# A change to a kernel

A Trainium2 kernel in Tile for eight cores. Each change is traced through the code before it is run; then its result is given, and at the end why.

## The inputs

From the reference program:

~~~python
D_MODEL = 1024
BATCH = 1
SEQ = 1024
DEPTH = 2
HEAD_DIM = 64
N_A_LAYERS = DEPTH // 2
N_B_LAYERS = DEPTH - N_A_LAYERS
MEM_LEN = 256
MEM_HEADS = 4
MEM_W = MEM_HEADS * HEAD_DIM
CONV_W = D_MODEL - MEM_W
CONV_K = 31
NSA_HEADS = (D_MODEL - MEM_W) // HEAD_DIM
NSA_W = NSA_HEADS * HEAD_DIM
NSA_KV_GROUPS = 2
HEADS_PER_GROUP = NSA_HEADS // NSA_KV_GROUPS
CMP_L = 32
CMP_STRIDE = 16
CMP_HID = 256
SEL_L = 64
N_SEL = 16
WIN = 512
Q_BLOCK = 128
D_FF = 4 * D_MODEL
KV_W = 6 * NSA_KV_GROUPS * HEAD_DIM
A_IN_W = 2 * CONV_W + MEM_W
B_IN_W = NSA_W + MEM_W + 3 * NSA_HEADS
kernel_name = 'yoco_conformer_nsa_hybrid'
~~~

The reference program's inputs, by name, type and shape, before any split over the cores:

~~~text
x: bfloat16 [1, 1024, 1024]
mem: bfloat16 [1, 256, 1024]
norm_mix_g: bfloat16 [2, 1024]
norm_mlp_g: bfloat16 [2, 1024]
mem_norm_g: bfloat16 [1024]
w_mem_kv: bfloat16 [2, 1024, 512]
mem_q_norm_g: bfloat16 [2, 64]
mem_k_norm_g: bfloat16 [2, 64]
w_out: bfloat16 [2, 1024, 1024]
w_mlp_in: bfloat16 [2, 1024, 4096]
w_mlp_out: bfloat16 [2, 4096, 1024]
a_w_in: bfloat16 [1, 1024, 1792]
a_b_glu: bfloat16 [1, 1536]
a_dw: bfloat16 [1, 31, 768]
a_dw_b: bfloat16 [1, 768]
a_ln_g: bfloat16 [1, 768]
a_ln_b: bfloat16 [1, 768]
b_w_in: bfloat16 [1, 1024, 1060]
b_gate_b: bfloat16 [1, 36]
b_q_norm_g: bfloat16 [1, 64]
kv_norm_g: bfloat16 [1024]
w_kv: bfloat16 [1024, 768]
k_norm_g: bfloat16 [3, 64]
cmp_pe_k: bfloat16 [32, 64]
cmp_pe_v: bfloat16 [32, 64]
cmp_w1_k: bfloat16 [2048, 256]
cmp_w2_k: bfloat16 [256, 64]
cmp_w1_v: bfloat16 [2048, 256]
cmp_w2_v: bfloat16 [256, 64]
~~~

## The kernel

This version passes the check below. Parts that the changes do not touch are left out, as marked.

~~~python
import numpy as np
import ml_dtypes
from concourse import mybir
import concourse.bass as bass
F32 = mybir.dt.float32
BF = mybir.dt.bfloat16
F16 = mybir.dt.float16
I32 = mybir.dt.int32
AF = mybir.ActivationFunctionType
ALU = mybir.AluOpType
AX = mybir.AxisListType
ALL = [list(range(8))]
NEG = -1.0e30
PAD = -60000.0
def input_shard_spec():
    return {}
def _tables():
    bf = ml_dtypes.bfloat16
    q = np.arange(128)
    causal = np.where(q[None, :] <= q[:, None], 0.0, NEG)
    far = np.where(q[None, :] > q[:, None], 0.0, NEG)
    n = np.arange(64)
    t = np.arange(1024)
    cm = np.where((n[None, :] * 16 + 31 <= t[:, None]) & (n[None, :] < 63), 0.0, NEG)
    cm = cm.reshape(8, 128, 64)
    cmt = np.zeros((8, 128, 128))
    cmt[:, :64, :] = cm.transpose(0, 2, 1)
    percore = np.concatenate([cm, cmt], axis=2)
    par = np.zeros((128, 2, 64))
    for p in range(2):
# ... lines 31 to 42 left out
def kernel(tc, ins, outs):
    nc = tc.nc
    V, S, G, T = nc.vector, nc.scalar, nc.gpsimd, nc.tensor
# ... lines 46 to 53 left out
    with es:
# ... lines 55 to 57 left out
        def big(shape=(128, 2, 512), dt=F32, name="pbig"):
            return pp.tile(list(shape), dt, tag="big", bufs=2, name=name)
        def small(shape=(128, 512), dt=F32, name="psm"):
            return pp.tile(list(shape), dt, tag="sm", bufs=3, name=name)
        def outp(shape=(128, 6, 65), dt=F32, name="po"):
            return pp.tile(list(shape), dt, tag="po", bufs=1, name=name)
        def slot(shape, dt, name):
            return cp.tile(list(shape), dt, tag="r8", bufs=13, name=name)
        def ring(shape, name):
            return slot(shape, BF, name)
        pid = nc.sync.partition_id()
        E = mybir.EngineType
        es.enter_context(tc.manual_schedule(engines={E.PE, E.Activation, E.DVE, E.Pool, E.SP}))
        def drain(*gens):
            for g in gens:
                for _ in g:
                    pass
        def weave(main, side, rate):
            acc = 0.0
            for _ in main:
                acc += rate
                while acc >= 1.0:
                    acc -= 1.0
                    next(side, None)
        x = ins["x"]
        dma = nc.sync.dma_start
        dw_rows = wk.tile([31, 768], BF, tag="q16", name="dw_rows")
        dma(out=dw_rows[:], in_=ins["a_dw"][0, :, :])
        cb = cp.tile([128, 128 * 6], BF, name="cb")
# ... lines 87 to 91 left out
        hb = cp.tile([128, 384], F16, name="hb")
        dma(out=hb[:], in_=d_h[:, :])
        id16, ones16, par16 = hb[:, 0:128], hb[:, 128:256], hb[:, 256:384]
        xm = cp.tile([128, 1024], BF, tag="xm", name="xm")
        dma(out=xm[:], in_=x[0, bass.ds(pid * 128, 128), :])
        xh = cp.tile([32, 1024], BF, tag="mixT", name="xh")
        dma(out=xh[:], in_=x[0, bass.ds((pid * 128 + 992) % 1024, 32), :])
        gb = {}
        def load_g(name, ap):
            t = cp.tile([128, 1024], BF, tag="gb", bufs=2, name="g_" + name)
            dma(out=t[:], in_=ap.partition_broadcast(128))
            gb[name] = t
        load_g("mix0", ins["norm_mix_g"][0, :])
        pv_rows = cp.tile([30, 128], BF, name="pv_rows")
# ... lines 106 to 112 left out
        fl = cp.tile([128, 8], F32, name="fl")
        dma(out=fl[:], in_=d_fl[bass.ds(pid, 1), :, :].rearrange("o p f -> (o p) f"))
        dwb = wk.tile([1, 768], BF, tag="ctmp", bufs=1, name="dwb")
        dma(out=dwb[:], in_=ins["a_dw_b"][0:1, :])
        a_w = ins["a_w_in"][0, :, :].rearrange("(k p) n -> p k n", p=128)
        g_rows = cp.tile([34, 128], BF, name="g_rows")
# ... lines 119 to 123 left out
        k_rows = cp.tile([4, 64], BF, name="k_rows")
# ... lines 125 to 128 left out
        awq = cp.tile([128, 8, 256], BF, tag="r4", bufs=3, name="awq")
        dma(out=awq[:], in_=a_w[:, :, 1536:1792])
        memx = cp.tile([128, 2, 1024], BF, tag="r4", bufs=3, name="memx")
        dma(out=memx[:], in_=ins["mem"][0, :, :].rearrange("(a p) d -> p a d", p=128))
        load_g("mem", ins["mem_norm_g"][:])
        gh = cp.tile([128, 2, 64], BF, name="gh")
# ... lines 135 to 137 left out
        def load_wmk(l):
            w = slot([128, 8, 512], BF, f"wmk{l}")
            dma(out=w[:], in_=ins["w_mem_kv"][l, :, :].rearrange("(k p) n -> p k n", p=128))
            wmk.append(w)
# ... lines 142 to 149 left out
        def touch(w):
            if gate[0] is not None:
                G.tensor_copy(w[0:1, 0, 0:1], gate[0])
        def load_wout(l):
            v = ins["w_out"][l, :, :].rearrange("(k p) n -> p k n", p=128)
            us = []
            for i in range(2):
                w = ring([128, 4, 1024], f"wo{l}_{i}")
                if i == 0:
                    touch(w)
                dma(out=w[:], in_=v[:, 4 * i : 4 * i + 4, :])
                us.append(w)
            return us
        def load_mlp(l):
            vi = ins["w_mlp_in"][l, :, :].rearrange("(k p) n -> p k n", p=128)
            vo = ins["w_mlp_out"][l, :, :].rearrange("(f p) n -> p f n", p=128)
            wi, wo = [], []
            for i in range(8):
                w = ring([128, 8, 512], f"wi{l}_{i}")
                dma(out=w[:], in_=vi[:, :, i * 512 : (i + 1) * 512])
                wi.append(w)
            for i in range(8):
                w = ring([128, 16, 256], f"wp{l}_{i}")
                dma(out=w[:], in_=vo[:, (i % 2) * 16 : (i % 2 + 1) * 16, (i // 2) * 256 : (i // 2 + 1) * 256])
                wo.append(w)
            return wi, wo
        wo0 = load_wout(0)
        mlp0 = load_mlp(0)
        mhalf = cp.tile([128, 1], F32, name="mhalf")
        V.memset(mhalf[:], -0.5)
        def rsqrt(dst, src, eps):
            p, n = src.shape
            ve = wk.tile([128, 16], F32, tag="ve", bufs=2, name="ve")
            V.tensor_scalar(out=ve[0:p, 0:n], in0=src, scalar1=eps, scalar2=None, op0=ALU.add)
            G.tensor_tensor(out=dst, in0=ve[0:p, 0:n], in1=mhalf[0:p, :].to_broadcast([p, n]), op=ALU.pow)
        def sumsq(src, dst):
            p, n = src.shape
            jk = wk.tile([128, 1024], BF, tag="junk", bufs=2, name="jk")
            S.activation(jk[0:p, 0:n], src, AF.Square, scale=0.03125, accum_out=dst)
        def rms_of(ss):
            rs = wk.tile([128, 1], F32, tag="rs", bufs=4, name="rs")
            rsqrt(rs[0 : ss.shape[0], :], ss, 1e-6)
            return rs
        def sum_tile(n=1):
            return wk.tile([128, 4], F32, tag="ss", bufs=4, name="ss")
        def norm_split(src, rs, g):
            h32 = cp.tile([128, 1024], F32, tag="xres", bufs=2, name="h32")
            V.scalar_tensor_tensor(out=h32[:], in0=src, scalar=rs[:, :], in1=g[:, :], op0=ALU.mult, op1=ALU.mult)
            hi = wk.tile([128, 1024], F16, tag="h16", bufs=2, name="hi")
            S.copy(hi[:], h32[:])
            lo = wk.tile([128, 1024], F16, tag="junk", bufs=2, name="lo")
            G.tensor_tensor(out=lo[:], in0=h32[:], in1=hi[:], op=ALU.subtract)
            return hi, lo
        def headnorm(src3, nh, gap, out3, out_lo=None, sq=None):
            fold = len(src3.shape) == 4
            view = (lambda t: t.rearrange("p (a b) d -> p a b d", a=src3.shape[1])) if fold else (lambda t: t)
            if sq is None:
                sq = wk.tile([128, 4, 64], F32, tag="hsq", bufs=2, name="hsq")
            S.activation(view(sq[:, 0:nh, :]), src3, AF.Square, scale=0.125)
            ss = wk.tile([128, 16], F32, tag="hss", bufs=2, name="hss")
            V.tensor_reduce(out=ss[:, 0:nh], in_=sq[:, 0:nh, :], axis=AX.X, op=ALU.add)
            rs = wk.tile([128, 16], F32, tag="hrs", bufs=3, name="hrs")
# ... lines 212 to 218 left out
            tmp = wk.tile([128, 4, 64], F32, tag="htmp", bufs=2, name="htmp")
# ... lines 220 to 228 left out
        def normed(xin, rs):
            xn = wk.tile([128, 1024], F16, tag="h16", bufs=2, name="xn")
            V.tensor_scalar(out=xn[:, 0:512], in0=xin[:, 0:512], scalar1=rs[:], scalar2=None, op0=ALU.mult)
            S.activation(xn[:, 512:1024], xin[:, 512:1024], AF.Copy, scale=rs[:])
            pts = []
            for b in range(2):
                pt = small([128, 4, 128], F16, "ptn")
                for k in range(4):
                    T.transpose(pt[:, k, :], xn[:, (4 * b + k) * 128 : (4 * b + k + 1) * 128], id16)
                pts.append(pt)
            return pts
        def with_gain(pts, dst, gc):
            V.tensor_tensor(out=dst[:, 0:4, :], in0=pts[0][:], in1=gc[:, 0:4].unsqueeze(2).to_broadcast([128, 4, 128]), op=ALU.mult)
            for k in range(4):
                S.activation(dst[:, 4 + k, :], pts[1][:, k, :], AF.Copy, scale=gc[:, 4 + k : 5 + k])
        def transpose8(h, p):
            pt = small([128, 8, 128], F16, "ptr")
            for k in range(8):
                T.transpose(pt[:, k, 0:p], h[0:p, k * 128 : (k + 1) * 128], id16[0:p, 0:p])
            return pt
        def warm(n):
            pw = big((128, 2, 512), F32, "pw")
            for _ in range(n):
                T.matmul(pw[:, 0, :], idb, cb[:, 0:512], start=True, stop=True, skip_group_check=True)
        km0 = cp.tile([128, 4, 256], F16, tag="km", name="km0")
        vm0 = cp.tile([128, 2, 4, 65], F16, tag="vm", name="vm0")
        kd0 = cp.tile([128, 4, 256], F16, tag="km0", name="kd0")
# ... lines 256 to 261 left out
        dwT = cp.tile([128, 6, 31], F32, name="dwT")
        V.tensor_scalar(out=dwT[:], in0=dwt[:, :, 0:31], scalar1=0.5, scalar2=None, op0=ALU.mult)
# ... lines 264 to 289 left out
        h_h = wk.tile([128, 1024], F16, tag="h16", bufs=2, name="h_h")
        V.scalar_tensor_tensor(out=h_h[0:32, :], in0=xh[:], scalar=rs_h[0:32, :], in1=gb["mix0"][0:32, :], op0=ALU.mult, op1=ALU.mult)
        hT = cp.tile([128, 8, 160], F16, tag="hTt", bufs=2, name="hT")
        hTl = cp.tile([128, 8, 128], F16, tag="hTt", bufs=2, name="hTl")
        pt = transpose8(h_m, 128)
        V.tensor_copy(hT[:, 0:4, 32:160], pt[:, 0:4, :])
        S.copy(hT[:, 4:8, 32:160], pt[:, 4:8, :])
        pt = transpose8(h_h, 32)
        V.tensor_copy(hT[:, :, 0:32], pt[:, :, 0:32])
        next(bd[2])
        drain(bd[0])
        pvt = small([128, 256], BF, "pvt")
        T.transpose(pvt[:, 0:30], pv_rows[:, :], idb[0:30, 0:30])
        T.transpose(pvt[:, 32:66], g_rows[0:34, :], idb[0:34, 0:34])
        T.transpose(pvt[0:64, 66:70], k_rows[:, :], idb[0:4, 0:4])
        pv = cp.tile([128, 30], F32, name="pv")
        V.tensor_copy(pv[:], pvt[:, 0:30])
        gT = cp.tile([128, 4, 8], F32, name="gT")
        V.tensor_copy(gT[:].rearrange("p a b -> p (a b)"), pvt[:, 32:64])
        gk = cp.tile([128, 6], F32, name="gk")
        V.tensor_copy(gk[:, 0:2], pvt[:, 64:66])
        V.tensor_copy(gk[0:64, 2:6], pvt[0:64, 66:70])
        V.tensor_scalar(out=gk[:, 0:1], in0=gk[:, 0:1], scalar1=gk[:, 1:2], scalar2=0.125, op0=ALU.mult, op1=ALU.mult)
        for i in (2, 4):
            V.tensor_scalar(out=gk[0:64, i : i + 1], in0=gk[0:64, i : i + 1], scalar1=gk[0:64, i + 1 : i + 2], scalar2=0.125, op0=ALU.mult, op1=ALU.mult)
        bgh = cp.tile([128, 6], F32, name="bgh")
        V.tensor_scalar(out=bgh[:], in0=pv[:, 6:12], scalar1=0.5, scalar2=None, op0=ALU.mult)
        lnp = cp.tile([128, 12], F32, name="lnp")
        V.tensor_scalar(out=lnp[:], in0=pv[:, 18:30], scalar1=0.5, scalar2=None, op0=ALU.mult)
        mixT = cp.tile([128, 8, 128], F16, tag="mixT", name="mixT0")
        gm = cp.tile([128, 1, 64], F32, name="gm")
        V.tensor_tensor(out=gm[:], in0=gh[:, 0:1, :], in1=gh[:, 1:2, :], op=ALU.mult)
        V.tensor_scalar(out=gm[:], in0=gm[:], scalar1=0.125, scalar2=None, op0=ALU.mult)
        vT = cp.tile([128, 6, 160], F16, tag="v2", name="vT")
        pcv = big((128, 2, 512), F32, "pcv")
        pcf = pcv[:].rearrange("p a b -> p (a b)")
        bst = wk.tile([128, 3, 6], F32, tag="bst", name="bst")
        def proj(j):
            ub = small([128, 2, 160], F32, "ub")
            for b in range(2):
                for k in range(8):
                    T.matmul(ub[:, b, :], aw[j // 2][:, k, b, (j % 2) * 128 : (j % 2 + 1) * 128], hT[:, k, :], start=(b == 0 and k == 0), stop=(k == 7), skip_group_check=True)
            ua = wk.tile([128, 160], F16, tag="ua", bufs=2, name="ua")
            S.activation(ua[:], ub[:, 0, :], AF.Identity, bias=pv[:, j : j + 1])
            th = wk.tile([128, 160], F32, tag="th", bufs=2, name="th")
            S.activation(th[:], ub[:, 1, :], AF.Tanh, bias=bgh[:, j : j + 1], scale=0.5)
            V.scalar_tensor_tensor(out=vT[:, j, :], in0=th[:], scalar=1.0, in1=ua[:], op0=ALU.add, op1=ALU.mult)
            V.tensor_scalar(out=vT[:, j, 0:32], in0=vT[:, j, 0:32], scalar1=fl[:, 0:1], scalar2=None, op0=ALU.mult)
        def conv(j):
            for k in range(31):
                T.matmul(pcf[:, j * 128 : (j + 1) * 128], vT[:, j, 2 + k : 130 + k], dgs[j][:, k, :], start=False, stop=(k == 30 and j in (3, 5)), skip_group_check=True)
            if j % 2 == 1:
                V.bn_stats(out=bst[:, j // 2, :], in_=pcf[:, (j - 1) * 128 : (j + 1) * 128])
        memT = cp.tile([128, 8, 256], F16, tag="r4", bufs=3, name="memT")
        memTl = cp.tile([128, 8, 256], F16, tag="r4", bufs=3, name="memTl")
# ... lines 345 to 349 left out
        pt = transpose8(h_ml, 128)
        S.copy(hTl[:], pt[:])
        pair = [norm_split(memx[:, a, :], rs_a[a], gb["mem"]) for a in range(2)]
        for i, dst in enumerate((memT, memTl)):
            for a in range(2):
                pt = transpose8(pair[a][i], 128)
                V.tensor_copy(dst[:, 0:4, a * 128 : (a + 1) * 128], pt[:, 0:4, :])
                S.copy(dst[:, 4:8, a * 128 : (a + 1) * 128], pt[:, 4:8, :])
            if i == 0:
                proj(0)
# ... lines 360 to 364 left out
                qm0 = wk.tile([128, 4, 2, 64], F16, tag="qm0", name="qm0")
                drain(headnorm(pq[:].rearrange("p (h d) -> p h d", h=4), 4, None, qm0[:, :, 0, :], qm0[:, :, 1, :]))
        next(bd[3])
        next(bd[3])
# ... lines 369 to 371 left out
        wkvB = cp.tile([128, 8, 256], BF, tag="r4", bufs=3, name="wkvB")
        wbs = [slot([128, 8, 512], BF, f"wb{i}") for i in range(2)]
        wbg = cp.tile([128, 8, 36], BF, name="wbg")
# ... lines 375 to 379 left out
        gateb = cp.tile([128, 36], BF, name="gateb")
        dma(out=gateb[:], in_=ins["b_gate_b"][0, :].partition_broadcast(128))
        pc_t = cp.tile([128, 192], BF, name="pc_t")
# ... lines 383 to 385 left out
        for nm_ in ("k", "v"):
# ... lines 387 to 389 left out
            w = cp.tile([128, 2, 64], BF, name="w2" + nm_)
            dma(out=w[:], in_=ins["cmp_w2_" + nm_][:, :].rearrange("(k p) n -> p k n", p=128))
            w2.append(w)
        pe_rows = cp.tile([16, 2, 128], BF, name="pe_rows")
# ... lines 394 to 396 left out
        def mem_kv0():
            pms = []
            for a in range(2):
# ... lines 400 to 403 left out
                for k in range(8):
                    T.matmul(pm[:, 0:256], memTl[:, k, asl], wmk[0][:, k, 0:256], start=False, stop=(k == 7), skip_group_check=True)
                S.copy(vm0[:, a, :, 0:64], pm[:, 256:512].rearrange("p (h d) -> p h d", h=4))
                kn = wk.tile([128, 4, 3, 64], F16, tag="kn0", bufs=1, name="kn0")
                hn = headnorm(pm[:, 0:256].rearrange("p (h d) -> p h d", h=4), 4, gm[:, 0, :], kn[:, :, 0, :], kn[:, :, 2, :])
                next(hn)
                yield
                drain(hn)
                V.tensor_copy(kn[:, :, 1, :], kn[:, :, 0, :])
                yield
# ... lines 414 to 417 left out
                V.tensor_copy(kd0[:, :, asl], pk[:, 0, :, :])
                S.copy(km0[0:64, :, asl], pk[0:64, 1, :, :])
                yield
            Kmem.append((kd0, km0))
            Vmem.append(vm0)
        def mem_kv1(km, vm):
            kn = wk.tile([128, 8, 64], F16, tag="kn", bufs=1, name="kn")
# ... lines 425 to 431 left out
            sq = cp.tile([128, 8, 64], F32, tag="r4", bufs=3, name="hsqm")
            hn = headnorm(pm[:, :, 0:256].rearrange("p a (h d) -> p a h d", h=4), 8, None, kn[:], None, sq[:])
            next(hn)
            yield
            drain(hn)
            yield
            S.copy(vm[:, :, :, 0:64], pm[:, :, 256:512].rearrange("p a (h d) -> p a h d", h=4))
            for a in range(2):
                pk = small([128, 4, 128], F16, "pk")
# ... lines 441 to 444 left out
        def query_copy(qt, h0, nh):
            qa = wk.tile([128, 6, 128], F16, tag="qa", bufs=2, name="qa")
            G.tensor_copy(qa[:, 0:nh, :], qt[:, h0 : h0 + nh, :])
            return qa
        def with_max(qa, nh, m):
            nm = wk.tile([128, 6], F16, tag="nm", bufs=3, name="nm")
            V.tensor_scalar(out=nm[:, 0:nh], in0=m[:, 0:nh], scalar1=PAD, scalar2=-1.0, op0=ALU.max, op1=ALU.mult)
            per = (nh + 1) // 2
            for b in range(2):
                pr = small([128, 512], F32, "pr")
                for i in range(per):
                    T.matmul(pr[64:65, i * 128 : (i + 1) * 128], nm[:, b * per + i : b * per + i + 1], id16, start=True, stop=True)
                S.copy(qa[64:65, b * per : (b + 1) * per, :].rearrange("p h q -> p (h q)"), pr[64:65, 0 : per * 128])
            return per
        def weighted(nh, qa, per, tiles, k_of, v_of, mask_of, np_, done, out=outp):
            po = out()
            pts = []
            def scores(kt):
                st = big((128, 2, 512), F32, "st")
                mk = mask_of(kt)
                for b in range(2):
                    o = st[0:np_, b, 0 : per * 128]
                    k_of(kt, b, o, qa, mk is None)
                    if mk is not None:
                        T.matmul(o, idb[0:np_, 0:np_], mk.unsqueeze(1).to_broadcast([np_, per, 128]), start=False, stop=True)
                pt = wk.tile([128, 2, 384], F16, tag="pt", bufs=3, name="pt")
                S.activation(pt[0:np_, :, 0 : per * 128], st[0:np_, :, 0 : per * 128], AF.Exp)
                pts.append(pt)
            def values(kt):
                for h in range(nh):
                    T.matmul(
                        po[:, h, :],
                        pts[kt][0:np_, h // per, (h % per) * 128 : (h % per + 1) * 128],
                        v_of(kt, h),
                        start=(kt == 0 and h == 0),
                        stop=(kt == tiles - 1),
                        skip_group_check=True,
                    )
# ... lines 483 to 492 left out
        def recip_sum(po, nh):
            rc = wk.tile([128, 6], F32, tag="rc", bufs=3, name="rc")
            V.tensor_scalar(out=rc[:, 0:nh], in0=po[:, 0:nh, 64], scalar1=1e-30, scalar2=None, op0=ALU.max)
            V.reciprocal(out=rc[:, 0:nh], in_=rc[:, 0:nh])
            return rc
        def mem_attention(l, qts, out3):
            pairs = list(zip(Kmem[l], qts))
            last = len(pairs) - 1
            m = wk.tile([128, 6], F32, tag="m6", bufs=3, name="m6")
# ... lines 502 to 512 left out
            def k_of(kt, b, o, qa, stop):
                for h in range(2):
                    for i, (kt_, q) in enumerate(pairs):
                        T.matmul(o[:, h * 128 : (h + 1) * 128], kt_[:, 2 * b + h, kt * 128 : (kt + 1) * 128], q[:, 2 * b + h, :], start=(i == 0), stop=(i == last))
            def done(po):
                rc = recip_sum(po, 4)
                V.tensor_tensor(out=out3, in0=po[:, 0:4, 0:64], in1=rc[:, 0:4].unsqueeze(2).to_broadcast([128, 4, 64]), op=ALU.mult)
            yield from weighted(4, qa, per, 2, k_of, lambda kt, h: Vmem[l][:, kt, h, :], lambda kt: None, 128, done)
        def mem_branch0():
# ... lines 522 to 524 left out
            qt0 = cp.tile([128, 4, 128], F16, name="qt0")
            V.tensor_copy(qt0[:], pqt[:])
            qth = cp.tile([128, 4, 128], F16, tag="qtm", name="qth")
            G.memset(qth[64:128, :, :], 0.0)
            S.copy(qth[0:64, :, :], pqt[0:64, :, :])
            yield
            yield from mem_kv0()
            mo = wk.tile([128, 4, 64], F16, tag="kk", name="mo")
# ... lines 533 to 547 left out
        next(bd[3])
        drain(bd[2])
        drain(bd[1])
        next(mb)
        proj(4)
# ... lines 553 to 577 left out
        conv(5)
        drain(mb)
        mv_ = wk.tile([128, 2], F32, tag="mv", name="mv_")
        V.bn_aggr(out=mv_[:], in_=bst[:].rearrange("p a b -> p (a b)"))
        rl = wk.tile([128, 1], F32, tag="rl", name="rl")
        rsqrt(rl[:], mv_[:, 1:2], 1e-5)
        nb = wk.tile([128, 1], F32, tag="nb", name="nb")
        V.scalar_tensor_tensor(out=nb[:], in0=mv_[:, 0:1], scalar=-1.0, in1=rl[:], op0=ALU.mult, op1=ALU.mult)
        yn = wk.tile([128, 768], F16, tag="h16", bufs=2, name="yn")
        V.tensor_scalar(out=yn[:, 0:512], in0=pcf[:, 0:512], scalar1=mv_[:, 0:1], scalar2=rl[:], op0=ALU.subtract, op1=ALU.mult)
        S.activation(yn[:, 512:768], pcf[:, 512:768], AF.Identity, bias=nb[:], scale=rl[:])
        yy = wk.tile([128, 6, 128], F16, tag="yy", bufs=1, name="yy")
        ty = wk.tile([128, 6, 128], F16, tag="ty", bufs=1, name="ty")
# ... lines 591 to 599 left out
        for i in range(2):
            sl = slice(3 * i, 3 * i + 3)
            S.activation(ty[:, sl, :], yy[:, sl, :], AF.Tanh)
            V.scalar_tensor_tensor(out=mixT[:, sl, :], in0=ty[:, sl, :], scalar=1.0, in1=yy[:, sl, :], op0=ALU.add, op1=ALU.mult)
        def out_proj(wo, xin, xo, early, late):
            ss = sum_tile()
            px = big((128, 2, 512), F32, "px")
            def mm(b, k, first, last):
                mT, kk_ = k
                T.matmul(px[:, b, :], mT, wo[kk_ // 4][:, kk_ % 4, b * 512 : (b + 1) * 512], start=first, stop=last)
            for n, k in enumerate(early):
                for b in range(2):
                    mm(b, k, n == 0, False)
# ... lines 613 to 621 left out
        x1 = cp.tile([128, 1024], F32, tag="xres", bufs=2, name="x1")
# ... lines 623 to 625 left out
        def mlp(l, xin, rs, g, wi, wo, finish, between, chunks):
            hm = cp.tile([128, 8, 128], F16, tag="hTt", bufs=2, name="hm")
            with_gain(normed(xin, rs), hm, g)
            hid = cp.tile([128, 32, 128], F16, tag="hk", name=f"hid{l}")
            for u in range(8):
                ph = small([128, 4, 128], F32, "ph")
                for f in range(4):
                    for k in range(8):
                        T.matmul(ph[:, f, :], wi[u][:, k, f * 128 : (f + 1) * 128], hm[:, k, :], start=(k == 0), stop=(k == 7))
                r_ = wk.tile([128, 4, 128], F16, tag="relu", bufs=2, name="relu")
                S.activation(r_[:], ph[:], AF.Relu)
                V.tensor_tensor(out=hid[:, 4 * u : 4 * u + 4, :], in0=r_[:], in1=r_[:], op=ALU.mult)
            between()
            for c, (c0, c1) in enumerate(chunks):
                px = small([128, 256], F32, "pmo")
                q = c0 // 256
                for f in range(32):
                    T.matmul(px[:, 0 : c1 - c0], hid[:, f, :], wo[2 * q + f // 16][:, f % 16, c0 - q * 256 : c1 - q * 256], start=(f == 0), stop=(f == 31))
                finish(c, slice(c0, c1), px[:, 0 : c1 - c0])
        x2 = cp.tile([128, 1024], F32, tag="xres", bufs=2, name="x2")
        s2_ = sum_tile()
        def fin0(c, cs, px):
            V.tensor_tensor(out=x2[:, cs], in0=px, in1=x1[:, cs], op=ALU.add)
            sumsq(x2[:, cs], s2_[:, c : c + 1])
        qtm1 = cp.tile([128, 4, 128], F16, tag="qtm", name="qtm1")
        qt1 = cp.tile([128, 12, 128], F16, tag="qt1", name="qt1")
        Kg = slot([128, 15, 256], F16, "Kg")
        Vg = slot([128, 15, 256], F16, "Vg")
        Vs = cp.tile([128, 8, 2, 65], F16, tag="v2", name="Vs")
        Vw = cp.tile([128, 5, 2, 65], F16, name="Vw")
        Vc = cp.tile([64, 2, 65], F16, name="Vc")
        Kc = cp.tile([128, 2, 64], F16, name="Kc")
        km1 = cp.tile([128, 4, 256], F16, tag="km", name="km1")
        vm1 = cp.tile([128, 2, 4, 65], F16, tag="vm", name="vm1")
        def fills():
            G.memset(km1[64:128, :, :], 0.0)
            G.memset(km1[64:65, :, :], 1.0)
            G.memset(vm1[:, :, :, 64:65], 1.0)
            for t in (qtm1, qt1):
                G.memset(t[64:128, :, :], 0.0)
                G.memset(t[64:66, :, :], 1.0)
                G.memset(t[64:65, :, :], 0.0)
            G.memset(Vs[:, :, :, 64:65], 1.0)
            G.memset(Vw[:, :, :, 64:65], 1.0)
            G.memset(Vc[:, :, 64:65], 1.0)
            G.memset(Kc[64:128, :, :], 0.0)
            G.memset(Kc[64:65, :, :], 1.0)
        def between0():
            fills()
            for t in (Kg, Vg):
                G.memset(t[:, 0:7, :], 0.0)
        mlp(0, x1[:], rs_1, gT[:, 0, :], mlp0[0], mlp0[1], fin0, between0, [(256 * c, 256 * c + 256) for c in range(4)])
        mk1 = mem_kv1(km1, vm1)
        next(mk1)
        Ka = cp.tile([128, 4, 1024], F16, tag="hk", name="Ka")
        for i in range(4):
            dma(out=Ka[64:128, i, :], in_=d_kr[bass.ds(pid, 1), :, :].rearrange("o p f -> (o p) f"))
        s2s = sum_tile()
        V.tensor_reduce(out=s2s[:, 0:1], in_=s2_[:], axis=AX.X, op=ALU.add)
        rs_x = rms_of(s2s[:, 0:1])
        hkT = cp.tile([128, 8, 128], F16, tag="hTt", bufs=2, name="hkT")
        hqT = cp.tile([128, 8, 128], F16, tag="hTt", bufs=2, name="hqT")
        pts = normed(x2[:], rs_x)
        next(mk1)
        with_gain(pts, hkT, gT[:, 2, :])
        with_gain(pts, hqT, gT[:, 3, :])
        next(mk1)
        Cg = cp.tile([128, 8, 256], F16, tag="r4", bufs=3, name="Cg")
        with tc.collective(replica_groups=ALL, shared_outs=[Kg[:, 7:15, :], Cg[:], Vg[:, 7:15, :]], sems=3) as cc:
            pkv = small([128, 512], F32, "pkv")
            for k in range(8):
                T.matmul(pkv[:], hkT[:, k, :], wkvA[:, k, :], start=(k == 0), stop=(k == 7))
            kk = wk.tile([128, 2, 2, 64], F16, tag="kk", name="kk")
            hn = headnorm(pkv[:].rearrange("p (a b d) -> p a b d", a=2, d=64)[:, :, 0:2, :], 4, None, kk[:].rearrange("p g a d -> p a g d"))
            next(hn)
            vsend = wk.tile([128, 256], F16, tag="vsend", bufs=3, name="vsend")
            S.copy(vsend[:].rearrange("p (a d) -> p a d", a=2), pkv[:].rearrange("p (a b d) -> p a b d", a=2, b=2)[:, :, 1, :])
            pu = [outp([128, 512], F32, "pu0")]
            for k in range(8):
                T.matmul(pu[0][:], hqT[:, k, :], wbs[0][:, k, :], start=(k == 0), stop=(k == 7))
            pkc_ = small([128, 256], F32, "pkc_")
            for k in range(8):
                T.matmul(pkc_[:], hkT[:, k, :], wkvB[:, k, :], start=(k == 0), stop=(k == 7))
            drain(hn)
            csend0 = wk.tile([128, 256], F16, tag="vsend", bufs=3, name="csend0")
            S.copy(csend0[:], pkc_[:])
            q16 = wk.tile([128, 16, 64], F16, tag="q16", name="q16")
            hsq = cp.tile([128, 2, 8, 64], F32, tag="r4", bufs=3, name="hsq8")
            pk = small([128, 2, 128], F16, "pk1")
            for g in range(2):
                T.transpose(pk[:, g, :], kk[:, g, :, :].rearrange("p a d -> p (a d)"), id16)
            ksend = wk.tile([128, 2, 128], F16, tag="ksend", name="ksend")
            V.tensor_scalar(out=ksend[:], in0=pk[:], scalar1=gk[:, 0:1], scalar2=None, op0=ALU.mult)
            pcs = small([128, 4, 64], F32, "pcs")
            for i in range(4):
                for p in range(2):
                    T.matmul(pcs[64 * p : 64 * p + 64, i, :], csend0[:, i * 64 : (i + 1) * 64], par16[:, p * 64 : (p + 1) * 64], start=True, stop=True)
            csend = wk.tile([128, 4, 64], F16, tag="vsend", bufs=3, name="csend")
            V.tensor_copy(csend[:], pcs[:])
            for (dst, src), r in zip(
                ((Kg[:, 7:15, :], ksend[:].rearrange("p i t -> p (i t)")), (Cg[:], csend[:].rearrange("p i t -> p (i t)")), (Vg[:, 7:15, :], vsend[:])),
                cc.sems,
            ):
                inc = cc.remote_dma_broadcast_einops(dst, src, remote_sem=r, repeat="R p f -> S p R f")
                cc.wait_inc(r, inc, acquire=[dst])
        gate[0] = Vg[0:1, 7, 0:1]
        def q_norm(b, c0, n):
            return headnorm(pu[b][:, c0 : c0 + n * 64].rearrange("p (h d) -> p h d", d=64), n, None, q16[:, 8 * b + c0 // 64 : 8 * b + c0 // 64 + n, :], None, hsq[:, b, :, :])
        q0 = q_norm(0, 0, 6)
        next(q0)
        next(mk1)
        pu.append(small([128, 512], F32, "pu1"))
        for k in range(8):
            T.matmul(pu[1][:], hqT[:, k, :], wbs[1][:, k, :], start=(k == 0), stop=(k == 7))
        gate[0] = Cg[0:1, 0, 0:1]
        drain(q0)
        q1 = [q_norm(0, 384, 2), q_norm(1, 0, 8)]
        for g in q1:
            next(g)
        def q_t(c0):
            n = 4 if c0 == 12 else 6
            pt = small([128, 8, 128], F16, "pqt")
            for h in range(n):
                T.transpose(pt[0:64, h, :], q16[:, c0 + h, :], id16)
            if c0 == 12:
                S.copy(qtm1[0:64, :, :], pt[0:64, 0:4, :])
            elif c0 == 0:
                V.tensor_copy(qt1[0:64, 0:3, :], pt[0:64, 0:3, :])
                S.copy(qt1[0:64, 3:6, :], pt[0:64, 3:6, :])
            else:
                S.copy(qt1[0:64, 6:12, :], pt[0:64, 0:6, :])
        ppe = small([128, 2, 16], BF, "ppe")
        for i in range(2):
            T.transpose(ppe[:, i, :], pe_rows[:, i, :], idb[0:16, 0:16])
        peT = cp.tile([128, 2, 16], BF, name="peT")
        S.copy(peT[:], ppe[:])
        hb_c = cp.tile([128, 4], F32, name="hb_c")
        phb = small([128, 4], F32, "phb")
        for it in range(4):
            for lp in range(16):
                T.matmul(phb[:, it : it + 1], w1[it // 2][:, lp, (it % 2) * 128 : (it % 2 + 1) * 128], peT[:, it // 2, lp : lp + 1], start=(lp == 0), stop=(lp == 15), skip_group_check=True)
        S.copy(hb_c[:], phb[:])
        warm(3)
        q_t(0)
        warm(6)
        gates = cp.tile([128, 12, 3], F32, name="gates")
        def other_queries():
            pg = small([128, 36], F32, "pg")
            for k in range(8):
                T.matmul(pg[:], hqT[:, k, :], wbg[:, k, :], start=(k == 0), stop=(k == 7))
            gf = gates[:].rearrange("p h b -> p (h b)")
            V.tensor_tensor(out=gf, in0=pg[:], in1=gateb[:], op=ALU.add)
            yield
            q_t(6)
            yield
            q_t(12)
            S.activation(gf, gf, AF.Tanh, scale=0.5)
            V.tensor_scalar(out=gf, in0=gf, scalar1=1.0, scalar2=0.5, op0=ALU.add, op1=ALU.mult)
            yield
        mix1 = cp.tile([128, 1024], F16, tag="xm", name="mix1")
        dv = V.partition_id()
        def key_window(i):
            a, g = divmod(i, 2)
            V.tensor_copy(Ka[0:64, i, :].rearrange("p (r t) -> p r t", t=128), Kg[64 * a : 64 * a + 64, bass.ds(dv, 8), g * 128 : (g + 1) * 128])
        def value_window(dst, c0, off, n):
            for g in range(2):
                V.tensor_copy(dst[:, :, g, 0:64], Vg[:, bass.ds(dv + off, n), c0 + g * 64 : c0 + (g + 1) * 64])
        acc = cp.tile([128, 12, 64], F32, tag="c3", name="acc")
        def gated_sums(src, n, g, br):
            rc = recip_sum(src, n)
            if br is not None:
                V.tensor_tensor(out=rc[:, 0:n], in0=rc[:, 0:n], in1=gates[:, g * 6 : g * 6 + 6, br], op=ALU.mult)
            return rc[:, 0:n].unsqueeze(2).to_broadcast([128, n, 64])
        def combine(po, n, g, br, first, out=None):
            ps = cp.tile([128, 6, 65], F32, tag="r4", bufs=3, name="posb")
            S.copy(ps[:, 0:n, :], po[:, 0:n, :])
            bc = gated_sums(ps, n, g, br)
            dst = acc[:, g * 6 : g * 6 + 6, :] if out is None else out
            if first or out is not None:
                G.tensor_tensor(out=dst, in0=ps[:, 0:n, 0:64], in1=bc, op=ALU.mult)
            else:
                tmp = wk.tile([128, 6, 64], F32, tag="ctmp", bufs=1, name="ctmp")
                G.tensor_tensor(out=tmp[:], in0=ps[:, 0:n, 0:64], in1=bc, op=ALU.mult)
                G.tensor_tensor(out=dst, in0=dst, in1=tmp[:], op=ALU.add)
        def combine_last(po, g, br):
            bc = gated_sums(po, 6, g, br)
            tmp = wk.tile([128, 6, 64], F32, tag="ctmp", bufs=1, name="ctmp")
            V.tensor_tensor(out=tmp[:], in0=po[:, :, 0:64], in1=bc, op=ALU.mult)
            V.tensor_tensor(out=mix1[:, g * 384 : g * 384 + 384].rearrange("p (h d) -> p h d", d=64), in0=acc[:, g * 6 : g * 6 + 6, :], in1=tmp[:], op=ALU.add)
        class Stage:
            ready = False
            def prepare(self):
                if self.qa_tag == "qa":
                    self.qa = wk.tile([128, 6, 128], F16, tag="qa", bufs=2, name="qa")
                else:
                    self.qa = cp.tile([128, 6, 128], F16, tag=self.qa_tag, bufs=2, name="qa")
                G.tensor_copy(self.qa[:, 0 : self.nh, :], self.qt[:, self.h0 : self.h0 + self.nh, :])
            def shift(self):
                nh, per = self.nh, self.nh // 2
                if self.m2 is not None:
                    self.m = wk.tile([128, 6], F32, tag="m6", bufs=3, name="m6")
                    V.tensor_reduce(out=self.m[:], in_=self.m2[:], axis=AX.X, op=ALU.max)
                nm = wk.tile([128, 6], F16, tag="nm", bufs=3, name="nm")
                V.tensor_scalar(out=nm[:, 0:nh], in0=self.m[:, 0:nh], scalar1=PAD, scalar2=-1.0, op0=ALU.max, op1=ALU.mult)
                yield
                for b in range(2):
                    pr = small([128, 512], F32, "pr")
                    for i in range(per):
                        T.matmul(pr[64:65, i * 128 : (i + 1) * 128], nm[:, b * per + i : b * per + i + 1], id16, start=True, stop=True)
                    (V.tensor_copy if b == 1 and self is slc0 else S.copy)(self.qa[64:65, b * per : (b + 1) * per, :].rearrange("p h q -> p (h q)"), pr[64:65, 0 : per * 128])
                self.ready = True
                yield
            def scores(self, kt):
                per, np_ = self.nh // 2, self.np_
                st = big((128, 2, 512), F32, "st")
                mk = self.mask_of(kt)
                for b in range(2):
                    o = st[0:np_, b, 0 : per * 128]
                    self.keys(kt, b, o, mk is None)
                    if mk is not None:
                        T.matmul(o, idb[0:np_, 0:np_], mk.unsqueeze(1).to_broadcast([np_, per, 128]), start=False, stop=True)
                self.pt = pt = wk.tile([128, 2, 384], F16, tag="pt", bufs=3, name="pt")
                S.activation(pt[0:np_, :, 0 : per * 128], st[0:np_, :, 0 : per * 128], AF.Exp)
                return pt
            def values(self, kt, pt):
                per = self.nh // 2
                if kt == 0:
                    self.po = outp()
                for h in range(self.nh):
                    T.matmul(
                        self.po[:, h, :],
                        pt[0 : self.np_, h // per, (h % per) * 128 : (h % per + 1) * 128],
                        self.v_of(kt, h),
                        start=(kt == 0 and h == 0),
                        stop=(kt == self.tiles - 1),
                        skip_group_check=True,
                    )
                if kt == self.tiles - 1:
                    self.finish(self.po)
        class Branch(Stage):
            nh, np_, qt = 6, 128, qt1
            def __init__(self, g, nk, koff, kidx, mask, v_of, mask_of, finish, qa_tag):
                self.__dict__.update(locals())
                self.h0, self.tiles = g * 6, nk // 128
                self.m2 = wk.tile([128, 6, 2], F32, tag="m12", bufs=3, name="m2")
            def maxima(self):
                half = self.nk // 2
                for h in range(6):
                    for i in range(2):
                        o = i * half
                        pf = small([128, 512], F32, "ps1")
                        ms_ = [(c - o, mk) for c, mk in self.mask if o <= c < o + half]
                        T.matmul(pf[:, 0:half], qt1[:, self.h0 + h, :], Ka[:, self.kidx, self.koff + o : self.koff + o + half], start=True, stop=not ms_, skip_group_check=True)
                        for i_, (c, mk) in enumerate(ms_):
                            T.matmul(pf[:, c : c + 128], idb, mk, start=False, stop=(i_ + 1 == len(ms_)), skip_group_check=True)
                        V.tensor_reduce(out=self.m2[:, h, i : i + 1], in_=pf[:, 0:half], axis=AX.X, op=ALU.max)
                        yield
            def keys(self, kt, b, o, stop):
                T.matmul(o, Ka[:, self.kidx, self.koff + kt * 128 : self.koff + (kt + 1) * 128], self.qa[:, b * 3 : b * 3 + 3, :], start=True, stop=stop)
        class Compressed(Stage):
            nh, np_, tiles, qt, m2 = 6, 64, 1, qt1, None
            def __init__(self, g, finish, qa_tag):
                self.__dict__.update(locals())
                self.h0 = g * 6
            def maxima(self):
                self.m = wk.tile([128, 6], F32, tag="m6", bufs=3, name="m6")
                ps = small([128, 6, 64], F32, "psc")
                T.matmul(ps[:], idb, pc_t[:, 0:64].unsqueeze(1).to_broadcast([128, 6, 64]), start=True, stop=False, skip_group_check=True)
                for h in range(6):
                    T.matmul(ps[:, h, :], qt1[:, self.h0 + h, :], Kc[:, self.g, :], start=False, stop=(h == 5), skip_group_check=True)
                V.tensor_reduce(out=self.m[:], in_=ps[:], axis=AX.X, op=ALU.max)
                yield
            def mask_of(self, kt):
                return pc_t[0:64, 64:192]
            def v_of(self, kt, h):
                return Vc[:, self.g, :]
            def keys(self, kt, b, o, stop):
                T.matmul(o, Kc[:, self.g, :], self.qa[:, b * 3 : b * 3 + 3, :], start=True, stop=stop)
        class Memory(Stage):
            nh, np_, tiles, qt, h0, m2 = 4, 128, 2, qtm1, 0, None
            def __init__(self, finish, qa_tag):
                self.__dict__.update(locals())
            def maxima(self):
                self.m = wk.tile([128, 6], F32, tag="m6", bufs=3, name="m6")
                for b in range(2):
                    pm = small([128, 2, 256], F32, "pms")
                    for h in range(2):
                        T.matmul(pm[:, h, :], qtm1[:, 2 * b + h, :], km1[:, 2 * b + h, :], start=True, stop=True)
                    V.tensor_reduce(out=self.m[:, 2 * b : 2 * b + 2], in_=pm[:], axis=AX.X, op=ALU.max)
                    yield
            def mask_of(self, kt):
                return None
            def v_of(self, kt, h):
                return vm1[:, kt, h, :]
            def keys(self, kt, b, o, stop):
                for h in range(2):
                    T.matmul(o[:, h * 128 : (h + 1) * 128], km1[:, 2 * b + h, kt * 128 : (kt + 1) * 128], self.qa[:, 2 * b + h, :], start=True, stop=True)
        def branch_end(n, g, br, first, out=None):
            return lambda po: combine(po, n, g, br, first, out)
        def slc_stage(g, tag):
            return Branch(g, 1024, 0, g, ((896, caus),), lambda kt, h: Vs[:, kt, g, :], lambda kt: causT if kt == 7 else None, branch_end(6, g, 1, g == 0), tag)
        def win_stage(g, finish, tag):
            return Branch(g, 640, 384, 2 + g, ((0, far), (512, caus)), lambda kt, h: Vw[:, kt, g, :], lambda kt: {0: farT, 4: causT}.get(kt), finish, tag)
        slc0, slc1 = slc_stage(0, "qa"), slc_stage(1, "hTt")
        win0, win1 = win_stage(0, branch_end(6, 0, 2, False), "gb"), win_stage(1, lambda po: combine_last(po, 1, 2), "qa")
        mem1 = Memory(branch_end(4, 0, None, True, mix1[:, 768:1024].rearrange("p (h d) -> p h d", h=4)), "qa")
        cmp0, cmp1 = Compressed(0, branch_end(6, 0, 0, False), "gb"), Compressed(1, branch_end(6, 1, 0, True), "hTt")
        def compress():
            C2 = cp.tile([128, 4, 520], F16, tag="r4", bufs=3, name="C2")
            G.memset(C2[:, :, 512:520], 0.0)
            yield
            for i in range(4):
                (V.tensor_copy if i < 2 else S.copy)(C2[:, i, 0:512].rearrange("p (r t) -> p r t", t=64), Cg[:, :, i * 64 : (i + 1) * 64])
            uu2 = cp.tile([128, 2, 4, 128], F32, tag="r4", bufs=3, name="uu2")
            uu, u2 = uu2[:, 0, :, :], uu2[:, 1, :, :]
            ge = wk.tile([128, 4, 128], F16, tag="relu", bufs=2, name="ge")
            pkc = [None]
            def hidden(i):
                for t in range(2):
                    it = i * 2 + t
                    ph = small([128, 128], F32, "phid")
                    for lp in range(16):
                        w = w1[i][:, lp, t * 128 : (t + 1) * 128]
                        T.matmul(ph[:, 0:128], w, C2[:, 2 * i : 2 * i + 2, lp : lp + 505 : 8], start=(lp == 0), stop=(lp == 15), skip_group_check=True)
                        if lp % 4 == 3:
                            yield
                    S.activation(uu[:, it, :], ph[:, 0:128], AF.Identity, bias=hb_c[:, it : it + 1])
                    S.activation(u2[:, it, :], uu[:, it, :], AF.Square)
            def gelu(i):
                sl = slice(2 * i, 2 * i + 2)
                V.scalar_tensor_tensor(out=u2[:, sl, :], in0=u2[:, sl, :], scalar=1.0 / 0.044715, in1=uu[:, sl, :], op0=ALU.add, op1=ALU.mult)
                yield
                S.activation(u2[:, sl, :], u2[:, sl, :], AF.Tanh, scale=0.7978845608028654 * 0.044715)
                yield
                V.scalar_tensor_tensor(out=ge[:, sl, :], in0=u2[:, sl, :], scalar=1.0, in1=uu[:, sl, :], op0=ALU.add, op1=ALU.mult)
                yield
            def keys_end():
                yield from gelu(0)
                pkc = small([128, 64], F32, "pkc")
                for t in range(2):
                    T.matmul(pkc[:], ge[:, t, :], w2[0][:, t, :], start=(t == 0), stop=(t == 1))
                kc_raw = wk.tile([128, 1, 64], F32, tag="kc_raw", name="kc_raw")
                V.tensor_scalar(out=kc_raw[:, 0, :], in0=pkc[:], scalar1=0.5, scalar2=None, op0=ALU.mult)
                kc16 = wk.tile([128, 1, 64], F16, tag="kc16", name="kc16")
                hn = headnorm(kc_raw[:], 1, None, kc16[:])
                next(hn)
                yield
                drain(hn)
                yield
                pkt = small([128, 128], F16, "pkt")
                T.transpose(pkt[0:64, :], kc16[:, 0, :], id16)
                V.tensor_scalar(out=Kc[0:64, :, :], in0=pkt[0:64, :].rearrange("p (g n) -> p g n", g=2), scalar1=gk[0:64, 2:3], scalar2=None, op0=ALU.mult)
                yield
            def values_end():
                yield from gelu(1)
                pvc = small([64, 2, 64], F32, "pvc")
                for g in range(2):
                    for t in range(2):
                        T.matmul(pvc[:, g, :], ge[:, 2 + t, g * 64 : (g + 1) * 64], w2[1][:, t, :], start=(t == 0), stop=(t == 1))
                S.activation(Vc[:, :, 0:64], pvc[:], AF.Copy, scale=0.5)
                yield
            yield from hidden(0)
            ke = keys_end()
            for _ in hidden(1):
                next(ke, None)
                yield
            ve_ = values_end()
            for _ in ke:
                next(ve_, None)
                yield
            yield from ve_
        def mixed(a, b, n=1):
            for _ in a:
                for _ in range(n):
                    next(b, None)
                yield
        def chain(*gens):
            for g in gens:
                yield from g
        cm = compress()
        oq = other_queries()
        next(cm)
        key_window(0)
        drain(*q1)
        next(cm)
        slc0.prepare()
        wo1 = load_wout(1)
        mlp1 = load_mlp(1)
        def take(g, n):
            for _ in range(n):
                next(g, None)
                yield
        pre = chain(cm, oq, mk1)
        drain(mixed(slc0.maxima(), pre, 2))
        drain(slc0.shift())
        def call(f, *a):
            f(*a)
            yield
        key_window(2)
        value_window(Vs, 0, 0, 8)
        win0.prepare()
        mem1.prepare()
        early = chain(pre, mem1.maxima(), mem1.shift())
        small_ones = chain(call(cmp0.prepare), call(cmp1.prepare), cmp0.maxima(), cmp1.maxima(), cmp0.shift(), cmp1.shift())
        side = chain(
            mixed(win0.maxima(), early),
            early,
            call(value_window, Vw, 128, 3, 5),
            win0.shift(),
            call(key_window, 1),
            mixed(slc1.maxima(), small_ones),
            small_ones,
            call(slc1.prepare),
            slc1.shift(),
            call(key_window, 3),
            call(win1.prepare),
            win1.maxima(),
            win1.shift(),
        )
        seq = [(st, kt) for st in (slc0, mem1, win0, cmp0, cmp1, slc1, win1) for kt in range(st.tiles)]
        rates = [2.4] * 25 + [0] * 5
        pts, owed = [], 0.0
        for n, (st, kt) in enumerate(seq):
            while not st.ready:
                next(side)
            pts.append(st.scores(kt))
            owed += rates[n]
            while owed >= 1.0:
                owed -= 1.0
                next(side, None)
            if n >= 2:
                seq[n - 2][0].values(seq[n - 2][1], pts[n - 2])
        drain(side)
        mixT1 = cp.tile([128, 8, 128], F16, tag="mixT", name="mixT1")
        x3 = cp.tile([128, 1024], F32, tag="xres", bufs=2, name="x3")
        def transposed(ks):
            pt = small([128, 8, 128], F16, "ptr")
            for i, k in enumerate(ks):
                T.transpose(pt[:, i, :], mix1[:, k * 128 : (k + 1) * 128], id16)
            return pt
        S.copy(mix1[:, 0:384], acc[:, 0:6, :].rearrange("p h d -> p (h d)"))
        pt = transposed((0, 1, 2, 6, 7))
        S.copy(mixT1[:, 0:3, :], pt[:, 0:3, :])
        S.copy(mixT1[:, 6:8, :], pt[:, 3:5, :])
        op1 = out_proj(wo1, x2[:], x3, [(mixT1[:, k, :], k) for k in (0, 1, 2, 6, 7)], [(mixT1[:, k, :], k) for k in (3, 4, 5)])
        for n in range(len(seq) - 2, len(seq)):
            seq[n][0].values(seq[n][1], pts[n])
        next(op1)
        pt = transposed((3, 4, 5))
        V.tensor_copy(mixT1[:, 3:6, :], pt[:, 0:3, :])
        rs_3 = next(op1)
        out_v = outs[0][0, :, :].rearrange("(r t) d -> t r d", r=8)
        chunks = [(0, 256), (256, 512), (512, 768), (768, 896), (896, 1024)]
        fins, cc1 = [], []
        def between1():
            for i in range(2):
                fins.append(slot([128, 2, 8, 256], BF, f"fin{i}"))
            views = []
            for c0, c1 in chunks:
                q = c0 // 256
                views.append(fins[q // 2][:, q % 2, :, c0 - q * 256 : c1 - q * 256])
            cc1.append(views)
            cc1.append(es.enter_context(tc.collective(replica_groups=ALL, shared_outs=[f[:] for f in fins], sems=len(chunks))))
        def fin1(c, cs, px):
            views, cc = cc1
            ob = wk.tile([128, 256], BF, tag="vsend", bufs=3, name="ob")
            ob = ob[:, 0 : cs.stop - cs.start]
            V.tensor_tensor(out=ob, in0=px, in1=x3[:, cs], op=ALU.add)
            inc = cc.remote_dma_broadcast_einops(views[c], ob, remote_sem=cc.sems[c], repeat="R p f -> S p R f")
            cc.wait_inc(cc.sems[c], inc, acquire=[views[c]])
            dma(out=out_v[:, :, cs], in_=views[c])
        mlp(1, x3[:], rs_3, gT[:, 1, :], mlp1[0], mlp1[1], fin1, between1, chunks)
~~~

## The check

Each version is built for the chip and then run in the instruction-level simulator with its race detector on. The run must end, and the outputs must be finite and agree with the reference within bounds. A version can fail by a data race, a semaphore race, a deadlock, NaN or inf, wrong values, a read of memory that it has not written, or a refusal by the build. The simulator fills memory that was never written with NaN and refuses most reads of bytes that still belong to an earlier tile. Tile gives a tile its slot at its first write; tiles of one tag take their slots in the order in which the code first writes them, while other ready work may be reordered; a deadlock over slots is found when the kernel is built.

## Change 1, to the kernel above

~~~diff
--- before.py
+++ after.py
@@ -750,10 +750,11 @@
             if c0 == 12:
                 S.copy(qtm1[0:64, :, :], pt[0:64, 0:4, :])
             elif c0 == 0:
-                V.tensor_copy(qt1[0:64, 0:3, :], pt[0:64, 0:3, :])
-                S.copy(qt1[0:64, 3:6, :], pt[0:64, 3:6, :])
+                V.tensor_copy(qt1[0:64, 0:6, :], pt[0:64, 0:6, :])
             else:
                 S.copy(qt1[0:64, 6:12, :], pt[0:64, 0:6, :])
+        warm(3)
+        q_t(0)
         ppe = small([128, 2, 16], BF, "ppe")
         for i in range(2):
             T.transpose(ppe[:, i, :], pe_rows[:, i, :], idb[0:16, 0:16])
@@ -765,9 +766,7 @@
             for lp in range(16):
                 T.matmul(phb[:, it : it + 1], w1[it // 2][:, lp, (it % 2) * 128 : (it % 2 + 1) * 128], peT[:, it // 2, lp : lp + 1], start=(lp == 0), stop=(lp == 15), skip_group_check=True)
         S.copy(hb_c[:], phb[:])
-        warm(3)
-        q_t(0)
-        warm(6)
+        warm(2)
         gates = cp.tile([128, 12, 3], F32, name="gates")
         def other_queries():
             pg = small([128, 36], F32, "pg")
@@ -1006,8 +1005,6 @@
         oq = other_queries()
         next(cm)
         key_window(0)
-        drain(*q1)
-        next(cm)
         slc0.prepare()
         wo1 = load_wout(1)
         mlp1 = load_mlp(1)
@@ -1015,7 +1012,11 @@
             for _ in range(n):
                 next(g, None)
                 yield
-        pre = chain(cm, oq, mk1)
+        def second():
+            yield
+            drain(*q1)
+            yield
+        pre = chain(second(), cm, oq, mk1)
         drain(mixed(slc0.maxima(), pre, 2))
         drain(slc0.shift())
         def call(f, *a):
~~~

### Trace

1. The hunks, in order.
 - Hunk 1: the `c0 == 0` branch of `q_t` writes `qt1[0:64, 0:6, :]` with one VectorE copy instead of a VectorE and a ScalarE half. `warm(3)` and `q_t(0)` move ahead of `ppe` (PSUM tags "big" and "sm").
 - Hunk 2: the old `warm(3)`, `q_t(0)`, `warm(6)` go and `warm(2)` stays.
 - Hunk 3: `drain(*q1)` and the second `next(cm)` leave the straight line; `slc0.prepare()` follows `key_window(0)` directly.
 - Hunk 4: a generator `second()` (yield, `drain(*q1)`, yield) goes in front of `pre = chain(second(), cm, oq, mk1)`.

2. Hunk 1, operands. `pt` is `small([128, 8, 128], F16)`: 8*128*2 = 2048 bytes, one bank. Six heads at [0:64, 0:6, :] are written by six transposes, and one VectorE read from PSUM to SBUF is legal. The widths agree: 6 by 128 on both sides. Does `q_t(0)` in its new place read ready data? It reads `q16[:, 0..5, :]`. `q0 = q_norm(0, 0, 6)` writes `q16[:, 0:6]`, and `drain(q0)` stands above the def. That line closes it.

3. Slots of tag "sm", bufs=3. The order of first writes is now `pu1`, `pqt`, `ppe`, `phb`, then `ps1` of `slc0.maxima`. `pu1` is held until `drain(*q1)` has read it. Can the other two slots carry the rest? `pqt` is freed by its VectorE copy, `ppe` by `S.copy(peT[:], ppe[:])`, `phb` by `S.copy(hb_c[:], phb[:])`. None of these needs q1's second half. `ps1` number 0 gets a slot after `ppe`; its `tensor_reduce` comes before q1's drain on VectorE and depends on `qt1` heads 0 to 5 and `Ka`, not on q1. No cycle forms here. `warm` only takes slots of "big" (bufs=2), and its own `pw` tiles have no reader.

4. Hunk 3, Pool order. `load_wout(1)` issues `touch`, a GpSimd copy that reads `Cg[0:1, 0, 0:1]`, now ahead of q1's drain. `touch` waits for the arrival of `Cg` and for an "r8" slot. The collective's sends come from `ksend`, `csend`, `vsend`, emitted before, so the arrival does not depend on q1. Which older tile frees that "r8" slot cannot be counted fully, because some of the loads are left out; the layer-0 MLP weights, 16 of the tiles of that tag, have all been read by then. The part of `headnorm` after its first yield is left out as well.

5. Tag "r4": `C2` is first written by the memset in the remaining `next(cm)`, as before. `uu2` is first written by the Identity activation after the `lp` loop, and by then the copies that read `Cg` are emitted. `hsq8` is last touched at the latest in q1's drain, pull 2 of `pre`, also before `uu2`. The order of first writes stays C2, uu2, posb.

6. `q16` for q1: heads 6, 7 and 8..15 are written in `drain(*q1)`. Readers are `q_t(6)` and `q_t(12)` in `oq`, which comes after `second()` in the chain. That is sound within `pre`. What matters next is how far `pre` gets before the code outside it resumes.

7. Count the yields.
 - `slc0.maxima` yields 6 * 2 = 12 times, and `mixed(..., pre, 2)` pulls two per trip: 24 pulls in all.
 - `cm` in full: 1 after the memset of `C2`; `hidden(0)`: lp = 3, 7, 11, 15 for two t, so 8; the `hidden(1)` loop: 8, each pulling `ke` once. `ke` has 3 from `gelu(0)`, 1 after `next(hn)`, 1 after `drain(hn)`, 1 at the end: 6, so it is exhausted within the 8. `for _ in ke` gives 0. `ve_` gives 3 + 1 = 4. Total 1 + 8 + 8 + 4 = 21.
 - `oq` has 3: the gate logits, `q_t(6)`, then `q_t(12)` with the Tanh.

8. Before the change: two were taken by `next(cm)`, so 19 remained. Pulls 1..19 are cm, 20 is the gate logits, 21 is `q_t(6)`, 22 is `q_t(12)`, 23 and 24 go to `mk1`. So `qtm1[0:64]` was written inside the `drain(mixed(...))`.

9. After the change: trip 1 makes pulls 1 and 2, the two yields of `second()`, with the drain of q1 in pull 2. One `next(cm)` was taken, so 20 remain: pulls 3..22 (a middle trip, trip 6, makes pulls 11 and 12, the first two of `hidden(1)`). Trip 12 makes pull 23, the gate logits, and pull 24, `q_t(6)`. The mixed loop ends. `q_t(12)` would be pull 25 and is not yet emitted.

10. What runs between there and pull 25? `drain(slc0.shift())` touches only slc0. Then `key_window(2)`, `value_window(Vs, 0, 0, 8)`, `win0.prepare()` (heads 0..5 of `qt1`, written), and `mem1.prepare()`. That last one runs at once, not as a generator: `G.tensor_copy(self.qa[:, 0 : self.nh, :], self.qt[:, self.h0 : self.h0 + self.nh, :])` with `qt` = `qtm1`, h0 = 0, nh = 4. It reads `qtm1[:, 0:4, :]` on all 128 partitions. `early = chain(pre, ...)`, which would deliver pull 25, is only built afterwards and is first pulled in the `seq` loop.

11. Who has written `qtm1` by then? `fills()` writes `qtm1[64:128]`, `[64:66]` and `[64:65]`, partitions 64 and up only. The sole writer of partitions 0..63 in the printed code is `S.copy(qtm1[0:64, :, :], pt[0:64, 0:4, :])` in `q_t(12)`. Could Tile reorder the copy behind it? Dependencies follow the order of the code: the copy is emitted first, so the later write is made to wait for it as a WAR, never the reverse. The bytes of partitions 0..63 belong to tag "qtm", whose earlier tile is `qth`, fully written in `mem_branch0`; they still hold that tile's data. The simulator refuses such a read.

12. The remaining places. `qt1` heads 6..11 are written at pull 24, before `cmp1.prepare` and `slc1.prepare` read them. The gates' final form is made at pull 25, inside `early`; the first `combine` with a branch comes from the values of slc0's last tile. That is met long after `mem1.prepare`, so it need not be followed.

13. Weighing. The PSUM and pool moves close. The shift of three pulls (two from `second()`, one from the dropped `next(cm)`) pushes `q_t(12)` past `mem1.prepare()`, on every schedule. The forecast is that the GpSimd copy of `qtm1` is met first, reading partitions 0..63 that this tile has not written and that still hold `qth`'s data.

Verdict before the run: it reads memory that it has not written, or goes out of bounds (chance of passing: 3 in 100).

### Result

The version read memory that it had not written, or went out of bounds.

~~~text
concourse.bass_interp.WorkerFailure: Worker process crashed during simulation: 1 (exit code 1), 2 (exit code 1), 3 (exit code 1), 4 (exit code 1), 5 (exit code 1), 6 (exit code 1), 7 (exit code 1), 8 (exit code 1)
Worker 1 raised RuntimeError: Attempt to read data for sbuf tensor qtm1_1040 (id: 159) accessed memory that's potentially conflicting with
- qth_512 (line 527, id: 116)
(The other workers' errors are in this exception's `raised`, and on stderr.)
~~~

## Trying a fix

Steps 9 to 11 found this fault: qtm1_1040 is the tile that mem1.prepare() reads, and qth_512, id 116, is the older tile of tag "qtm". The repair has to emit q_t(12) before that copy; placing the copy behind pre does so for any yield count.

~~~diff
--- before.py
+++ after.py
@@ -1026,6 +1026,5 @@
         value_window(Vs, 0, 0, 8)
         win0.prepare()
-        mem1.prepare()
-        early = chain(pre, mem1.maxima(), mem1.shift())
+        early = chain(pre, call(mem1.prepare), mem1.maxima(), mem1.shift())
         small_ones = chain(call(cmp0.prepare), call(cmp1.prepare), cmp0.maxima(), cmp1.maxima(), cmp0.shift(), cmp1.shift())
         side = chain(
~~~

The chain exhausts pre, and with it q_t(12), before it copies qtm1, and still copies before mem1.shift() writes row 64 of qa. The first writes of tag "qa" stay slc0, mem1, win1, so its two slots suffice. One extra yield is harmless: the seq loop pulls side until mem1 is ready. The gates are finished at the first side pull, before slc0's combine. What remains open is a slot wait hidden in the left-out loads. Chance of passing: 89 in 100.

The patched version passed the check.

The pass confirms that `q_t(12)` now comes before the copy of `qtm1`; the patched version was not run on a chip. The patch cures the order and keeps every line of the change. It gives up only the copy's place ahead of the `seq` loop: the copy now comes behind the rest of `pre`, and `call` adds one yield to `early`. The forecast left the slot waits of left-out loads open; the build found no deadlock. The printed code shows no other place to mend. The new order of `touch` before q1's drain was not tested alone.

## Why change 1 failed

The rule that decides is in the check's description: the simulator refuses most reads of bytes that still belong to an earlier tile, and this GpSimd copy's read is one of them. Before the change `q_t(12)` fell on pull 22, inside the 24 pulls, and that alone protected the copy in the straight line.

A chip would be harmed too, by the code (not run): the emitted order copies layer 0's queries, and the memory scores would use them.

The trace in hindsight. Steps 9 to 11 decided it, and the result bears them out. One slip: step 1 says "`warm(2)` stays", but it is new, standing where `warm(6)` stood; nothing rests on it. The other numbers recount correctly, the 21 yields of `compress`, the 16 layer-0 MLP tiles and pull 22 before the change included. Step 4 rested in part on left-out loads and on the left-out rest of `headnorm`, and said so. Step 12 named no second fault, and none showed. The patched version's pass agrees with the moves closed in steps 2 to 5, as far as the simulator shows.

To carry over. When yields are added to a chain of generators that is pulled a fixed number of times, or pulls made before it are dropped, recount which writes still fall inside that number and compare them with the straight-line reads that follow. Here both counted: the two yields of `second()` alone would have put `q_t(12)` on pull 24, still inside, and the dropped `next(cm)` moved it to 25.
